# A change to a kernel

A Trainium2 kernel in raw Bass. Each change is traced through the code before it is run; then its result is given, and at the end why.

## The inputs

From the reference program:

~~~python
D_MODEL = 2048
BATCH = 1
SEQ = 256
DEPTH = 2
HEAD_DIM = 128
N_HEADS_A = D_MODEL // HEAD_DIM
N_KV_A = 4
ROT_DIM = HEAD_DIM // 4
IDX_HEADS = 16
IDX_DIM = 64
IDX_ROT = IDX_DIM // 4
TOPK_MAX = 256
N_HEADS_B = D_MODEL // HEAD_DIM
N_KV_B = 4
BLOCK_Q = 128
PLE_DIM = 256
ROPE_THETA = 500000.0
LN_EPS = 1e-5
N_A_LAYERS = DEPTH // 2
N_B_LAYERS = DEPTH - N_A_LAYERS
ALPHA = (2.0 * DEPTH) ** 0.25
BETA = (8.0 * DEPTH) ** -0.25
WIDTH_A = N_HEADS_A * HEAD_DIM
KVW_A = N_KV_A * HEAD_DIM
SPLITS_A = tuple(int(c) for c in np.cumsum([WIDTH_A, KVW_A, KVW_A, WIDTH_A, IDX_HEADS * IDX_DIM, IDX_DIM]))
COLS_A = WIDTH_A + 2 * KVW_A + WIDTH_A + IDX_HEADS * IDX_DIM + IDX_DIM + IDX_HEADS
WIDTH_B = N_HEADS_B * HEAD_DIM
KVW_B = N_KV_B * HEAD_DIM
DEPTH_2 = 1
MIX_WIDTH = D_MODEL
MLA_WIDTH = D_MODEL // 2
HGRN_WIDTH = MIX_WIDTH - MLA_WIDTH
MLA_HEADS = 8
MLA_V_DIM = MLA_WIDTH // MLA_HEADS
MLA_NOPE_DIM = 128
MLA_ROPE_DIM = 64
MLA_Q_RANK = D_MODEL // 4
N_MOD = 6
def setup_inputs(seed=0):
    out = dict(first_inputs(seed))
    for name, value in second_inputs(seed + 1).items():
        if name != "x":
            out[name + "_2"] = value
    return out
def setup_inputs(seed=0):
    import zlib
    import numpy as np
    out = dict(_drawn_inputs(seed))
    spreads = {}
    factors = {'b_mod_2': 3.718,
     'post_mix_g_2': 4.153,
     'pre_mlp_g_2': 4.052,
     'post_mlp_g_2': 4.531,
     'q_norm_g_2': 8.0,
     'kv_norm_g_2': 8.0,
     'hgrn_norm_g_2': 18.612,
     'hgrn_lb_logits_fwd_2': 4.75,
     'hgrn_lb_logits_bwd_2': 4.359}
    for name, (base, spread) in spreads.items():
        noise = np.random.default_rng([zlib.crc32(name.encode()), seed]).standard_normal(out[name].shape)
        drawn = base * np.exp(spread * noise) if base else spread * noise
        out[name] = __import__('jax').numpy.asarray(drawn.astype(out[name].dtype))
    for name, factor in factors.items():
        out[name] = (out[name] * factor).astype(out[name].dtype)
    return out
~~~

## The kernel

This version passes the check below. Parts that the changes do not touch are left out, as marked.

~~~python
from collections import defaultdict, namedtuple
from contextlib import ExitStack
import concourse.bass as bass
from concourse import mybir
F32 = mybir.dt.float32
F32R = mybir.dt.float32r
I32 = mybir.dt.int32
U8 = mybir.dt.uint8
ACT = mybir.ActivationFunctionType
ALU = mybir.AluOpType
AXX = mybir.AxisListType.X
P = 128
RB = 2
# ... lines 14 to 19 left out
GROUP = NH // NKV
# ... lines 21 to 33 left out
RING = 3
# ... lines 35 to 67 left out
    for n, (name, units, mods, kq, width) in enumerate(STAGES):
# ... lines 69 to 82 left out
PLAN = plan()
def raw_plan():
    at, slots, counts, before = 0, [], [], []
    last, n = [-1] * 4, [0] * 4
    for st in PLAN.values():
# ... lines 88 to 96 left out
    return slots, counts, before, sorted((last[k], k) for k in range(4))
RAW_SLOT, RAW_COUNT, RAW_BEFORE, RAW_LAST = raw_plan()
def quarter_at(st, u, j):
    return st.q0[u] + j + LEAD[st.mods[u]][j]
# ... lines 101 to 107 left out
class Lane:
# ... lines 109 to 111 left out
    def at(self, key="step"):
        return self.base.get(key, 0) + self.n[key]
    def did(self, ins):
        ins.then_inc(self.step, 1)
        self.n["step"] += 1
    def sync(self):
        self.eng.wait_ge(self.step, self.at())
    def link(self, ins):
        self.did(ins)
        self.sync()
    def loop(self, count, per, body, first=0):
# ... lines 123 to 153 left out
def crossed(x, half, flip=False):
# ... lines 155 to 178 left out
def memory(nc, ctx, d, out):
# ... lines 180 to 184 left out
    def sem(name):
        return ctx.enter_context(nc.semaphore(name))
    arena = nc.alloc_sbuf_tensor("arena", [P, WORDS], F32)
    base = nc.lookup_mloc(arena).addr
    def at(name, word, shape, dt=F32):
# ... lines 190 to 195 left out
    raw_arena = nc.alloc_sbuf_tensor("raw", [P, 4, 2048], F32)
    raw_base = nc.lookup_mloc(raw_arena).addr
    m.raw = raw_arena
# ... lines 199 to 204 left out
    m.hi, m.lo = sb("w_high", [P, RING, 2048], F32R), sb("w_low", [P, RING, 2048], F32R)
    m.xh, m.xl = sb("x_high", [P, KT, T], F32R), sb("x_low", [P, KT, T], F32R)
# ... lines 207 to 216 left out
    m.st = sb("stats", [P, RB, 4, 6])
    m.mv = sb("mean_var", [P, 2 * RB, 2])
    m.rstd = sb("rstd", [P, 2 * RB])
    m.msq = sb("mean_square", [P, 2 * RB])
    m.x_sq = sb("x_square_sums", [P, RB, 4])
    m.dummy = sb("credit_word", [P, 1])
    m.res = at("residual", 0, [P, RB, D])
# ... lines 224 to 228 left out
    m.x0t = at("x_t", 0, [P, KT, T])
# ... lines 230 to 306 left out
    m.z_pg = at_raw("z_row_post", 2048 * RAW_LAST[0][1], [P, D])
    m.g = ps("products", [P, 4, 512])
    m.t = ps("transposed", [P, 2, 512])
    m.u = ps("aside", [P, 2, 512])
# ... lines 311 to 313 left out
    m.s_landed = [sem(f"quarter_landed_{j}") for j in range(4)]
    m.s_raw_used = sem("raw_used")
    m.s_w_high = sem("w_high")
    m.s_w_used = sem("w_used")
    m.s_x_high_ready = sem("x_high_ready")
    m.s_x_low_ready = sem("x_low_ready")
    m.s_y_ready = sem("y_ready")
# ... lines 321 to 326 stand in the diff
    m.s_rows2_landed = sem("rows2_landed")
    m.s_gain_rows_landed = sem("gain_rows_landed")
    m.s_gain_ones = sem("mod_gain_ones")
    m.s_ple_landed = sem("ple_landed")
    m.s_res_stored = sem("res_stored")
    m.s_out_stored = sem("out_stored")
    m.s_cond_ready = sem("cond_ready")
# ... lines 334 to 343 left out
    m.s_first_rows = sem("first_rows_whole")
# ... lines 345 to 351 left out
    m.s_mlp_done = sem("mlp_done")
# ... lines 353 to 451 left out
ROWS_TWO = ((0, 0), (0, 1), (1, 0), (1, 1), (0, 2), (1, 2), (0, 3), (1, 3))
# ... lines 453 to 472 left out
def sync_program(nc, sp, m, d, out):
    lane = Lane(sp, m.s_pe_step)
    def load_quarter(st, u, j, src):
        at = quarter_at(st, u, j)
        if RAW_BEFORE[at] >= 0:
            sp.wait_ge(m.s_raw_used, RAW_BEFORE[at] + 5)
        k = RAW_SLOT[at]
        sp.dma_start(m.raw[:, k, 0:st.kq * st.width], src).then_inc(m.s_landed[k], 16)
    def load_tile(at, src):
        sp.wait_ge(m.s_raw_used, RAW_BEFORE[at] + 5)
        k = RAW_SLOT[at]
        sp.dma_start(m.raw[:, k, :], src).then_inc(m.s_landed[k], 16)
    def load_unit(name, u, after=()):
        st = PLAN[name]
# ... lines 487 to 493 left out
    def gemm(name, before_tail=None, next_too=True, after=()):
        st = PLAN[name]
# ... lines 496 to 500 left out
                before_tail()
            load_unit(name, 2 * i + 1, after)
            if next_too:
                load_unit(st.next, 0)
        gemm_turns(st, turn, tail)
    def bring(tile, src, s):
# ... lines 507 to 513 stand in the diff
        bring(m.posi[:, 0:RB], d.positions.rearrange("o (r p) -> p (o r)", p=P), m.s_pos_landed)
        bring(m.posi[:, RB:2 * RB], d.positions_2.rearrange("o (r p) -> p (o r)", p=P), m.s_pos_landed)
    bring(m.rot[:], d.rates, m.s_pos_landed)
    bring(m.cond[:], rows(d.c, D), m.s_cond_landed)
    bring(m.const[:], d.consts, m.s_const_landed)
    gemm("a_idx")
    bring(m.h_mask[:], d.level_masks.rearrange("p (a b) -> p a b", a=LEVELS - 1), m.s_h_consts)
    with nc.allow_non_contiguous_dma(reason="128 gains"):
        bring(m.h_ng[:], d.hgrn_g.rearrange("(p o) -> p o", o=1), m.s_h_consts)
    bring(m.m_rg[:, 0:QRANK], rows(d.q_norm_g, QRANK), m.s_h_consts)
    bring(m.m_rg[:, QRANK:], rows(d.kv_norm_g, KVRANK), m.s_h_consts)
    for name in ("a_qkv", "a_gate"):
        gemm(name)
    def x_rows_in():
        sp.wait_ge(m.s_a_done, NKV)
        bring(m.res[:], d.x.rearrange(tokens, p=P), m.s_x_landed)
    def norm_rows(layer):
        def gain():
            if layer:
                sp.wait_ge(m.s_b_done, NKV)
# ... lines 534 to 545 left out
    def c_rows():
        sp.wait_ge(m.s_y_ready, 20)
        sp.wait_ge(m.s_mod_stored, 32)
# ... lines 549 to 551 left out
    sp.wait_ge(m.s_ple_full, 8)
    for dr in range(2):
        bring(m.h_md_in[dr][:], d.spans[:, 9 * P * dr:9 * P * (dr + 1)].rearrange("p (b c) -> p b c", b=9), m.s_h_md_landed)
    sp.wait_ge(m.s_x4_ready, 4)
    bring(m.res_d.rearrange(tokens, p=P), m.res[:], m.s_res_stored)
    def unit_by_unit(name):
        for u in range(1 if name == "c_f" else 0, PLAN[name].units):
            load_unit(name, u)
            if name == "c_f" and u in (1, 2):
                sp.wait_ge(m.s_w_used, 4 * PLAN["c_f"].g0 + 8)
# ... lines 562 to 566 left out
    sp.wait_ge(m.s_m_pmt, 3)
    unit_by_unit("c_oh")
    sp.wait_ge(m.s_h_am, 2 * HH)
    bring(m.cond[:], rows(d.c, D), m.s_cond_landed)
    unit_by_unit("c_om")
    def x_rows():
        sp.wait_ge(m.s_m_done, MH + 2)
        sp.wait_ge(m.s_mod_stored, 48)
        bring(m.x_pg[:], rows(m.mod_d[2 * D:3 * D], D), m.s_gain_rows_landed)
        bring(m.x_g1[:], rows(m.mod_d[4 * D:5 * D], D), m.s_gain_rows_landed)
        sp.wait_ge(m.s_res_stored, 16)
        bring(m.res[:], m.res_d.rearrange(tokens, p=P), m.s_res2_landed)
        bring(m.x_sh[:], rows(m.mod_d[3 * D:4 * D], D), m.s_rows2_landed)
    x_rows()
    mlp = PLAN["mlp"]
    for u in range(mlp.units):
        load_unit("mlp", u)
# ... lines 584 to 593 stand in the diff
               (m.s_m_done, 2), (m.s_ple_free, 1)]
    credits += [(s, 1) for s in m.s_g_free + m.s_t_free]
    for n, (s, k) in enumerate(credits):
        if n:
            pool.wait_ge(credits[n - 1][0], 1)
        nc.gpsimd.memset(m.dummy[:], 0.0).then_inc(s, k)
    pool.wait_ge(m.s_a_ready, 1)
# ... lines 601 to 605 left out
def scalar_program(nc, act, m, d):
    lane = Lane(act, m.s_act_step)
    def high(st, u, js=range(4), aside=None):
        n = st.kq * st.width
        for j in js:
            at = quarter_at(st, u, j)
            act.wait_ge(m.s_landed[RAW_SLOT[at]], 16 * RAW_COUNT[at])
            act.wait_ge(m.s_w_used, 4 * (st.g0 + u) + j + 5 - RING)
            act.activation(m.hi[:, slot(st, u, j), 0:n], m.raw[:, RAW_SLOT[at], 0:n], ACT.Copy).then_inc(m.s_w_high, 1)
# ... lines 615 to 618 left out
    def product(st, i, k):
        act.wait_ge(m.s_w_used, 4 * (st.g0 + 2 * i + k) + 8)
# ... lines 621 to 630 left out
        st = PLAN[name]
# ... lines 632 to 653 left out
    def keep(tile, col, func=ACT.Copy):
        def take(st, i, k):
            src = product(st, i, k)
            act.activation(tile[:, :, bass.ds(col + st.width * (2 * i + k), st.width)], src, func).then_inc(m.s_g_free[k], 1)
# ... lines 658 to 660 left out
    def high_columns(k0, uses):
        for q in range(uses):
            n = lane.n["T"]
            act.wait_ge(m.s_t_full[n % 2], n // 2 + 1)
            act.activation(m.xh[:, k0 + 2 * q:k0 + 2 * q + 2, :], m.t[:, n % 2, :].rearrange("p (k t) -> p k t", k=2), ACT.Copy)\
               .then_inc(m.s_x_high_ready, 1)
            lane.n["T"] += 1
    def head_columns(k0, uses):
        for q in range(uses):
            n = lane.n["T"]
            act.wait_ge(m.s_t_full[n % 2], n // 2 + 1)
            act.activation(m.xh[:, k0 + 2 * q:k0 + 2 * q + 2, :], m.t[:, n % 2, :].rearrange("p (k t) -> p k t", k=2), ACT.Identity, scale=m.h_ng[:])\
               .then_inc(m.s_x_high_ready, 1)
            lane.n["T"] += 1
    def std(first=0, last=RB):
        lane.n["var"] += 1
        act.wait_ge(m.s_var_ready, lane.n["var"])
        act.activation(m.rstd[:, first:last], m.msq[:, first:last], ACT.Sqrt).then_inc(m.s_std_ready, 1)
    def row_high(items, some):
        for i in some:
            rb, c = items[i]
            n = lane.n["T"]
            act.wait_ge(m.s_t_full[n % 2], n // 2 + 1)
# ... lines 684 to 690 stand in the diff
    mod_bias(0, MODS_FIRST)
    act.wait_ge(m.s_cond_landed, 16)
    act.activation(m.cond[:], m.cond[:], ACT.Silu).then_inc(m.s_cond_ready, 1)
    act.wait_ge(m.s_angles_ready, 1)
    act.activation(m.cs[:, 0], m.turns[:], ACT.Sin).then_inc(m.s_sin_ready, 1)
    act.activation(m.cs[:, 1], m.ang[:], ACT.Sin).then_inc(m.s_sin_ready, 1)
    act.wait_ge(m.s_sin_ready, 2)
    gemm("a_idx", keep(m.pa, 5120))
    def index_aside(b):
        if b == KEYS_AT:
            act.wait_ge(m.s_a_ktp, 1)
            act.activation(m.a_ikt[:], m.u[:, 1, 0:T], ACT.Copy).then_inc(m.s_a_k_copied, 1)
# ... lines 703 to 710 left out
        if 0 <= t < IDX_PAIRS:
            act.wait_ge(m.s_a_iqt, t + 1)
            act.activation(m.a_iqt[:, t % 2], m.t[:, 0, 0:T], ACT.Copy).then_inc(m.s_a_iqc, 1)
# ... lines 714 to 720 left out
    def a_scores_aside(b):
        if b == A_KEYS_AT:
            act.wait_ge(m.s_a_ktp, 2)
            act.activation(m.a_kt[:].rearrange("p (a k) t -> p a (k t)", a=2), m.t[:], ACT.Copy).then_inc(m.s_a_k_copied, 1)
        t = b - A_DOTS_AT
        if 0 <= t < PAIRS:
            act.wait_ge(m.s_a_z, t + 1)
            for hh, bank in enumerate((m.t[:, 1], m.u[:, 1])):
                h = HD * (2 * t + hh)
                act.activation(m.pa[:, 0, h:h + HD], bank[:, 0:HD], ACT.Copy, scale=HD ** -0.5).then_inc(m.s_a_zc, 1)
                act.activation(m.a_l1[:, 2 * t + hh], bank[:, HD:3 * HD], ACT.Copy, scale=HD ** -0.5).then_inc(m.s_a_zc, 1)
        t = b - A_DOTS_AT + 1
        if 0 <= t < PAIRS:
            act.wait_ge(m.s_a_qtp, t + 1)
            act.activation(m.a_qt[:, t % 2], m.t[:, 0, :], ACT.Copy).then_inc(m.s_a_qtc, 1)
# ... lines 736 to 740 left out
    def group_high(c, transposed, done):
        act.wait_ge(transposed, c + 1)
        act.activation(m.xh[:, GROUP * c:GROUP * c + GROUP, :].rearrange("p (a k) t -> p a (k t)", a=2), m.pairs[c % 2][:], ACT.Copy).then_inc(done, 1)
    def probs_copied(c):
        for n in range(3):
# ... lines 746 to 749 left out
            act.activation(m.a_pt[c % 2][:, n], m.g[:, i % 4, :], ACT.Copy).then_inc(m.s_a_ptc, 1)
# ... lines 751 to 761 left out
    def norm_and_embed(name_out, name_ple, layer):
        gemm(name_out, nothing, late=3)
        rows_in(name_ple)
        def gate(st, i, k):
            if (layer, 2 * i + k) == (1, 3):
                act.wait_ge(m.s_first_rows, 3)
# ... lines 768 to 797 left out
    def scores_aside(b):
        if b == B_KEYS_AT:
            act.wait_ge(m.s_b_k_t, 1)
            act.activation(m.b_kt[:].rearrange("p (a k) t -> p a (k t)", a=2), m.t[:], ACT.Copy).then_inc(m.s_b_k_copied, 1)
        t = b - B_DOTS_AT
        if 0 <= t < PAIRS:
            act.wait_ge(m.s_b_z, t + 1)
            for hh, bank in enumerate((m.t[:, 1], m.u[:, 1])):
# ... lines 806 to 808 left out
                act.activation(m.b_z11[:, h:h + HD], bank[:, T:384], ACT.Copy, scale=HD ** -0.5).then_inc(m.s_b_zc, 1)
        t = b - B_DOTS_AT + 1
        if 0 <= t < PAIRS:
            act.wait_ge(m.s_b_qtp, t + 1)
            act.activation(m.b_qt[:, t % 2], m.t[:, 0, :], ACT.Copy).then_inc(m.s_b_qtc, 1)
# ... lines 814 to 846 left out
        st = PLAN["ple1"]
# ... lines 848 to 910 left out
    def by_rows(name, first, tile, func, col, slots, ahead):
        st, done = PLAN[name], first
        for u in range(st.units):
            for j in range(4):
                if j == 3:
                    if func == ACT.Silu:
                        slots(8 * (done + u) + 6)
                    for rb in range(RB):
                        if rb == 0:
                            act.wait_ge(m.s_r_done, done + u + 1)
                        else:
                            act.wait_ge(m.s_w_used, 4 * (st.g0 + u) + 8)
                        act.activation(tile[:, rb, col + st.width * u:col + st.width * (u + 1)], m.g[:, rb, 0:st.width], func).then_inc(m.s_r_free[rb], 1)
# ... lines 924 to 931 left out
        st = PLAN[name]
# ... lines 933 to 951 left out
    for q, bank in enumerate((m.u[:, 0], m.u[:, 1], m.g[:, 3])):
        act.wait_ge(m.s_m_pmt, q + 1)
        act.activation(m.xh[:, 2 * q:2 * q + 2, :], bank.rearrange("p (k t) -> p k t", k=2), ACT.Copy).then_inc(m.s_m_pmh, 1)
# ... lines 955 to 960 left out
    act.activation(m.mq[:].rearrange("p r h e -> p (r h) e")[:, :, NOPE + ROPE:], m.ones[:, 0:ROPE].unsqueeze(1).broadcast_to((P, RB * MH, ROPE)),
                   ACT.Copy, scale=0.0).then_inc(m.s_m_pad, 1)
    high_unit("uq", 0, [3])
    for j in range(4):
        act.wait_ge(m.s_w_used, 4 * uq.g0 + 4 + j + 1)
        act.activation(m.mq[:, :, 2 * j:2 * j + 2, 0:NOPE + ROPE],
                       m.g[:, 2 * (j % 2):2 * (j % 2) + 2, 0:384].rearrange("p r (h e) -> p r h e", h=2), ACT.Copy).then_inc(m.s_g_free[j % 2], 1)
# ... lines 968 to 975 left out
    for j in range(4):
        act.wait_ge(m.s_w_used, 4 * ukv.g0 + 4 + j + 1)
        act.activation(m.mkv[:, :, 512 * j:512 * j + 512], m.g[:, 2 * (j % 2):2 * (j % 2) + 2, :], ACT.Copy).then_inc(m.s_g_free[j % 2], 1)
# ... lines 979 to 983 left out
    def mla_slot(n):
        if n == 0:
            act.wait_ge(m.s_m_krt_t, 1)
            act.activation(m.m_krt[:], m.u[:, 1, 0:T], ACT.Copy).then_inc(m.s_m_krt_c, 1)
            for c, bank in enumerate((m.t[:, 0], m.t[:, 1], m.u[:, 0], m.u[:, 1])):
                act.wait_ge(m.s_m_ktp, c + 1)
                act.activation(m.m_ktt[:, 2 * c:2 * c + 2, :], bank.rearrange("p (h t) -> p h t", h=2), ACT.Copy).then_inc(m.s_m_ktc, 1)
        h, odd = divmod(n - MLA_FIRST_SLOT, 2)
        if 0 <= h < MH and not odd:
            act.wait_ge(m.s_m_qtp, h + 1)
            act.activation(m.m_qt[:].rearrange("p a t -> p (a t)"), m.t[:, 0, :], ACT.Copy).then_inc(m.s_m_qtc, 1)
        if 0 <= h - 1 < MH and not odd:
            act.wait_ge(m.s_m_ptp, h)
            act.activation(m.m_pt[:].rearrange("p a t -> p (a t)"), m.u[:, 0, :], ACT.Copy).then_inc(m.s_m_ptc, 1)
        if 0 <= h - 2 < MH and not odd:
            act.wait_ge(m.s_m_ogt, h - 1)
            act.activation(m.xh[:, h - 2, :], m.u[:, 1, T:2 * T], ACT.Copy).then_inc(m.s_m_xh, 1)
# ... lines 1001 to 1008 left out
    for b in range(8):
        u, j = divmod(b, 4)
        for rb in range(RB):
            mla_slot(2 * b + rb)
        if b % 2:
            k = (b // 2) % 2
            act.wait_ge(m.s_w_used, 4 * (oh.g0 + u) + 4 + j + 1)
            act.activation(m.mix[:, :, 512 * (b // 2):512 * (b // 2) + 512], m.g[:, 2 * k:2 * k + 2, :], ACT.Copy).then_inc(m.s_g_free[k], 1)
        st, v = (oh, b + 3) if b + 3 < 8 else (om, b - 5)
# ... lines 1018 to 1030 left out
    def whole(rb):
        std(rb, rb + 1)
        for c in range(4):
            act.wait_ge(m.s_x_added, 4 * rb + c + 1)
            act.activation(m.mix[:, rb, 512 * c:512 * c + 512], m.res[:, rb, 512 * c:512 * c + 512], ACT.Square, accum_out=m.x_sq[:, rb, c:c + 1]).then_inc(m.s_x_sq, 1)
# ... lines 1036 to 1045 left out
    mlp = PLAN["mlp"]
    def mlp_high(q, k, js=range(4)):
        high(mlp, 8 * q + k, js)
    def squares(q, k):
        act.wait_ge(m.s_w_used, 4 * (mlp.g0 + 8 * q + k) + 8)
# ... lines 1051 to 1053 left out
    def u_high(q, k):
        for half in range(2):
            b = (mlp_t0 + half) % 2
            act.wait_ge(m.s_t_full[b], (mlp_t0 + half) // 2 + 4 * q + k + 1)
            act.activation(m.uh[:, 4 * k + 2 * half:4 * k + 2 * half + 2, :], m.t[:, b, :].rearrange("p (k t) -> p k t", k=2), ACT.Copy)\
               .then_inc(m.s_x_high_ready, 1)
    mlp_t0 = lane.n["T"]
    def quarter(q, last):
        for k in range(8):
            if k == 4:
                mlp_high(q, 5, [0])
                u_high(q, 3)
                mlp_high(q, 5, [1, 2])
            elif k < 7 or not last:
                mlp_high(q, k + 1, range(3))
            if k < 4:
                squares(q, k)
            if last and k == 4:
                mod_store(3, MODS_MIXER, MODS_LAST)
            if 1 <= k <= 3:
                u_high(q, k - 1)
            if k < 7 or not last:
# ... lines 1076 to 1082 stand in the diff
    def low(st, u, js=range(4), aside=None):
        n = st.kq * st.width
        for j in js:
            at = quarter_at(st, u, j)
            dve.wait_ge(m.s_w_high, 4 * (st.g0 + u) + j + 1)
            r = slot(st, u, j)
            dve.tensor_tensor(m.lo[:, r, 0:n], m.raw[:, RAW_SLOT[at], 0:n], m.hi[:, r, 0:n].bitcast(F32), ALU.subtract).then_inc(m.s_raw_used, 1)
# ... lines 1090 to 1092 left out
            if aside:
                aside(j)
    def low_unit(name, u, js=range(4), aside=None):
        low(PLAN[name], u, js, aside)
    def mod_tile(tile, at):
        dve.wait_ge(m.s_landed[RAW_SLOT[at]], 16 * RAW_COUNT[at])
        w = m.raw[:, RAW_SLOT[at], :]
        stt(w, w, 1.0, m.cond[:], ALU.mult, ALU.mult, accum_out=m.modc[:, tile:tile + 1]).then_inc(m.s_raw_used, 1)
# ... lines 1101 to 1109 left out
    def product_done(st, i, k):
        dve.wait_ge(m.s_w_used, 4 * (st.g0 + 2 * i + k) + 8)
    def gemm(name, take=None, next_too=True, late=0, aside=None):
        st = PLAN[name]
# ... lines 1114 to 1135 left out
    def low_columns(k0, uses):
        for q in range(uses):
            n = lane.n["T"]
            dve.wait_ge(m.s_x_high_ready, lane.n["xh"] + 1)
# ... lines 1140 to 1144 left out
    def head_columns(k0, uses):
        for q in range(uses):
            n = lane.n["T"]
            dve.wait_ge(m.s_x_high_ready, lane.n["xh"] + 1)
# ... lines 1149 to 1154 left out
        st = PLAN[name]
# ... lines 1156 to 1158 left out
    def rope(x, heads, half, rates, rb, tmp, out=None):
# ... lines 1160 to 1162 left out
        by = [tmp[:, c, 0:heads * 2 * half].rearrange("p (h a e) -> p h a e", h=heads, a=2) for c in range(2)]
# ... lines 1164 to 1168 left out
    def inverse_std(first=0, last=RB):
        lane.n["std"] += 1
        dve.wait_ge(m.s_std_ready, lane.n["std"])
        lane.link(dve.reciprocal(m.rstd[:, first:last], m.rstd[:, first:last]))
    def row_low(items, i):
        rb, c = items[i]
        n = lane.n["T"]
        dve.wait_ge(m.s_x_high_ready, lane.n["xh"] + 1)
# ... lines 1177 to 1181 left out
    def spread(n_chunks):
        for rb in range(RB):
            lane.did(dve.bn_aggr(m.mv[:, rb, :], m.st[:, rb, 0:n_chunks, :]))
        lane.sync()
    def mean_square():
        mean, var = m.mv[:, 0:RB, 0], m.mv[:, 0:RB, 1]
        lane.link(dve.tensor_tensor(m.msq[:, 0:RB], mean, mean, ALU.mult))
        stt(m.msq[:, 0:RB], m.msq[:, 0:RB], RMS_EPS, var, ALU.add, ALU.add).then_inc(m.s_var_ready, 1)
    def row_mean_square(rb):
        mean, var = m.mv[:, rb, 0:1], m.mv[:, rb, 1:2]
        lane.link(dve.tensor_tensor(m.msq[:, rb:rb + 1], mean, mean, ALU.mult))
        stt(m.msq[:, rb:rb + 1], m.msq[:, rb:rb + 1], RMS_EPS, var, ALU.add, ALU.add).then_inc(m.s_var_ready, 1)
    def chunk(c):
        return slice(512 * c, 512 * c + 512)
# ... lines 1196 to 1213 left out
        normalise(1, 3)
        row_low(ROWS_TWO, 7)
    def arriving(normalise, following):
        for c in range(4):
            normalise(c)
            if c in (0, 3):
# ... lines 1220 to 1226 stand in the diff
        lane.n["xh"] += 1
        low_unit("a_idx", 0, [c])
    dve.wait_ge(m.s_pos_landed, 48)
    lane.link(dve.tensor_copy(m.posf[:], m.posi[:]))
    na = ROT_A + ROT_I
    for rb in range(RB):
        lane.did(dve.tensor_scalar(m.ang[:, rb, 0:na], m.rot[:, 0:na], m.posf[:, rb:rb + 1], None, ALU.mult))
        lane.did(dve.tensor_scalar(m.ang[:, rb, na:], m.rot[:, na:], m.posf[:, RB + rb:RB + rb + 1], None, ALU.mult))
    lane.sync()
    lane.link(dve.tensor_scalar(m.turns[:], m.ang[:], 0.15915494309189535, ROUND, ALU.mult, ALU.add))
    lane.link(dve.tensor_scalar(m.turns[:], m.turns[:], ROUND, None, ALU.subtract))
    for part in (TWO_PI_HI, TWO_PI_MID, TWO_PI_LO):
        lane.link(stt(m.ang[:], m.turns[:], -part, m.ang[:], ALU.mult, ALU.add))
    lane.link(dve.tensor_scalar(m.ang[:], m.ang[:], -3.1415925, 3.1415925, ALU.max, ALU.min))
    lane.link(stt(m.turns[:], m.ang[:], -1.0, m.ang[:], ALU.mult, ALU.max))
    dve.tensor_scalar(m.turns[:], m.turns[:], -1.0, 1.5707963267948966, ALU.mult, ALU.add).then_inc(m.s_angles_ready, 1)
# ... lines 1243 to 1246 left out
    for rb in range(RB):
# ... lines 1248 to 1281 left out
    for rb in range(RB):
# ... lines 1283 to 1288 left out
        for lg, first, last in ((lg0, 0, P), (lg1, P, 384)):
# ... lines 1290 to 1297 left out
    def head_low(bank, h):
        xl, xh = (x[:, bass.ds(h, 1), :].rearrange("p k t -> p (k t)") for x in (m.xl, m.xh))
        return dve.tensor_tensor(xl, m.t[:, bank, T:2 * T], xh.bitcast(F32), ALU.subtract)
    def group_low(c, high_ready, done):
        dve.wait_ge(high_ready, c + 1)
        xl, xh = (x[:, GROUP * c:GROUP * c + GROUP, :].rearrange("p (a k) t -> p a (k t)", a=2) for x in (m.xl, m.xh))
        dve.tensor_tensor(xl, m.pairs[c % 2][:], xh.bitcast(F32), ALU.subtract).then_inc(done, 1)
# ... lines 1305 to 1326 left out
    def norm_and_embed(name_out, name_ple, layer):
        def add(st, i, k):
# ... lines 1329 to 1334 left out
            stt(m.res[:, :, chunk(u)], m.res[:, :, chunk(u)], ALPHA, m.g[:, 2 * k:2 * k + 2, :], ALU.mult, ALU.add).then_inc(m.s_g_free[k], 1)
# ... lines 1336 to 1338 left out
        gemm(name_out, add, late=3)
# ... lines 1340 to 1343 left out
        def shifted(rb, c):
            x = m.res[:, rb, chunk(c)]
            stt(x, x, m.rstd[:, rb:rb + 1], m.row_b[:, chunk(c)], ALU.mult, ALU.add).then_inc(m.s_y_ready, 1)
# ... lines 1347 to 1350 left out
        def whole(rb):
            x = m.res[:, rb, chunk(3)]
            if rb == 0:
                dve.wait_ge(m.s_first_rows, 1 + layer)
                lane.link(stt(x, x, ALPHA, m.g[:, 2, :], ALU.mult, ALU.add))
            else:
                product_done(st_out, 1, 1)
                stt(x, x, ALPHA, m.g[:, 3, :], ALU.mult, ALU.add).then_inc(m.s_g_free[1], 1)
                dve.wait_ge(m.s_g_free[1], st_out.s0 // 2 + 3)
            lane.link(dve.bn_stats(m.st[:, rb, 3, :], x))
            lane.link(dve.bn_aggr(m.mv[:, rb, :], m.st[:, rb, 0:4, :]))
            dve.tensor_scalar(m.msq[:, rb:rb + 1], m.mv[:, rb, 1:2], LN_EPS, None, ALU.add).then_inc(m.s_var_ready, 1)
# ... lines 1363 to 1527 left out
    def decayed(h, group):
        dve.wait_ge(m.s_h_ex, 4 * h + 2 * group + 2)
        for l in range(4):
            half = P >> (4 * group + l)
# ... lines 1532 to 1611 left out
    for q, bank in enumerate((m.u[:, 0], m.u[:, 1], m.g[:, 3])):
# ... lines 1613 to 1635 left out
    for rb in range(RB):
# ... lines 1637 to 1654 left out
    for rb in range(RB):
# ... lines 1656 to 1662 left out
    def mla_slot(n):
# ... lines 1664 to 1678 left out
        if 0 <= h - 2 < MH and not odd:
            c = h - 2
            dve.wait_ge(m.s_m_xh, c + 1)
            dve.tensor_tensor(m.xl[:, c, :], m.u[:, 1, T:2 * T], m.xh[:, c, :].bitcast(F32), ALU.subtract).then_inc(m.s_m_done, 1)
# ... lines 1683 to 1690 left out
    def add_mix(b):
        k = b % 2
        dve.wait_ge(m.s_w_used, 4 * om.g0 + 4 + b + 1)
        x = m.mix[:, :, chunk(b % 4)]
        dve.tensor_tensor(x, x, m.g[:, 2 * k:2 * k + 2, :], ALU.add).then_inc(m.s_g_free[k], 1)
        dve.wait_ge(m.s_g_free[k], (om.s0 + b) // 2 + 2)
# ... lines 1697 to 1699 left out
    def add_row(b, rb):
# ... lines 1701 to 1705 left out
        else:
            dve.wait_ge(m.s_w_used, 4 * om.g0 + 4 + b + 1)
            dve.tensor_tensor(x, x, m.g[:, 2 * k + 1, :], ALU.add).then_inc(m.s_g_free[k], 1)
            dve.wait_ge(m.s_g_free[k], (om.s0 + b) // 2 + 2)
# ... lines 1710 to 1713 left out
    for k in range(2):
        dve.wait_ge(m.s_g_free[k], om.s0 // 2 + 1)
# ... lines 1716 to 1735 left out
    def whole(rb):
# ... lines 1737 to 1742 left out
        for c in range(4):
            x = m.res[:, rb, chunk(c)]
            stt(x, m.mix[:, rb, chunk(c)], m.rstd[:, rb:rb + 1], x, ALU.mult, ALU.add).then_inc(m.s_x_added, 1)
    def second(rb):
        dve.wait_ge(m.s_x_sq, 4 * rb + 4)
        lane.link(dve.tensor_reduce(m.msq[:, rb:rb + 1], m.x_sq[:, rb, :], AXX, ALU.add))
        dve.tensor_scalar(m.msq[:, rb:rb + 1], m.msq[:, rb:rb + 1], 1.0 / D, RMS_EPS, ALU.mult, ALU.add).then_inc(m.s_var_ready, 1)
        inverse_std(rb, rb + 1)
    def mlp_normed(rb, c):
        o = m.mix[:, rb, chunk(c)]
        lane.link(stt(o, m.res[:, rb, chunk(c)], m.rstd[:, rb:rb + 1], m.x_g1[:, chunk(c)], ALU.mult, ALU.mult))
        dve.tensor_tensor(o, o, m.x_sh[:, chunk(c)], ALU.add).then_inc(m.s_y_ready, 1)
# ... lines 1755 to 1789 left out
    mlp = PLAN["mlp"]
    dve.wait_ge(m.s_cond_ready, 2)
    t0, x0 = lane.n["T"], lane.n["xh"]
    def hidden_low(q, k):
        for half in range(2):
            b = (t0 + half) % 2
            dve.wait_ge(m.s_x_high_ready, x0 + 8 * q + 2 * k + half + 1)
# ... lines 1797 to 1799 left out
    def hidden_quarter(q, last):
        for k in range(8):
            if k == 4:
                low(mlp, 8 * q + 5, [0])
                hidden_low(q, 3)
                low(mlp, 8 * q + 5, [1, 2])
            elif k < 7 or not last:
                low(mlp, 8 * q + k + 1, range(3))
            if last and k == 3:
                mod_rows(3, MODS_MIXER, MODS_LAST)
            if 1 <= k <= 3:
                hidden_low(q, k - 1)
            if k < 7 or not last:
                low(mlp, 8 * q + k + 1, [3])
            if k >= 4:
                if last and k == 7:
                    dve.wait_ge(m.s_rows2_landed, 64)
# ... lines 1817 to 1822 stand in the diff
                ins = dve.tensor_tensor(y, y, products, ALU.add) if q else dve.tensor_copy(y, products)
                ins.then_inc(m.s_g_free[k % 2], 1)
                if last:
                    dve.wait_ge(m.s_g_free[k % 2], mlp.s0 // 2 + 4 * q + k // 2 + 2)
                    for rb in range(RB):
                        lane.did(dve.bn_stats(m.st[:, rb, k - 4, :], m.y[:, rb, chunk(k - 4)]))
    def gain_chunk(c):
        y = m.y[:, :, chunk(c)]
# ... lines 1831 to 1850 stand in the diff
                a, w = slice(P * rb, P * rb + P), (slot(st, u, j), slice(st.width * kk, st.width * kk + st.width))
                bank = m.g[:, 2 * pair + rb, 0:st.width]
                parts = ((xh, m.hi), (xh, m.lo), (xl, m.hi))
                for n, (x, wt) in enumerate(parts):
# ... lines 1855 to 1866 stand in the diff
    def unit(st, u, half_s, pair, xh=m.xh, xl=m.xl, aside=None):
        pe.wait_ge(m.s_g_free[pair], half_s + 1)
        for j in range(4):
            quarter(st, u, j, pair, 4 * j, j == 0, j == 3, xh, xl)
# ... lines 1871 to 1888 stand in the diff
        def pair(i, first=None):
            for k in range(2):
                if first and k == 0:
                    first(st)
                elif last and 2 * i + k == st.units - 1:
                    last(st, 2 * i + k, st.s0 // 2 + i, k, aside and (lambda j: aside(4 * (2 * i + k) + j)))
                else:
                    unit(st, 2 * i + k, st.s0 // 2 + i, k, aside=aside and (lambda j: aside(4 * (2 * i + k) + j)))
                if after:
                    after(2 * i + k)
        for i in range(st.units // 2):
            pair(i, None if i else first)
# ... lines 1901 to 1921 left out
    def arriving(x, y_total, per_chunk):
        def go(st):
            n, y = lane.n["T"], lane.n["y"]
            pe.wait_ge(m.s_g_free[0], st.s0 // 2 + 1)
# ... lines 1926 to 1937 left out
    def rows_arriving(x, items):
# ... lines 1939 to 1946 left out
        def begin():
# ... lines 1948 to 1950 left out
        def go(st):
            if n is None:
                begin()
            pe.wait_ge(m.s_g_free[0], st.s0 // 2 + 1)
            for i, (rb, c) in enumerate(items):
                pe.wait_ge(m.s_t_free[(n + i) % 2], (n + i) // 2 + 2)
                pe.wait_ge(m.s_raw_used, quarter_at(st, 0, c) + 5)
                ins = half(st, 0, c, m.g[:, rb], rb, 4 * c, c == 0, c == 3, (lambda: turn(i + 1)) if i + 1 < len(items) else None, 1 if i < 2 else 2)
                if (1 - rb, c) in items[:i]:
                    ins.then_inc(m.s_w_used, 1)
            lane.n["y"] += len(items)
        return begin, go
    def columns_split():
        n = lane.n["T"]
        for b in range(2):
            pe.wait_ge(m.s_t_free[b], (n + 1 - b) // 2 + 1)
    def pieces(dst, src, n, sem):
        for a in range(n):
            ins = pe.transpose(dst(a), src(a), m.ident)
# ... lines 1970 to 1978 stand in the diff
        for kv in range(NKV):
            for rb in range(RB):
                c = T * (kv % 2) + P * rb
                ins = pe.transpose(banks[:, kv // 2, c:c + P], src[:, rb, col0 + HD * kv:col0 + HD * kv + HD], m.ident)
        return ins
    def index_aside(b):
# ... lines 1985 to 2031 left out
    def probs_transposed(c):
        pe.wait_ge(m.s_a_p, 2 * GROUP * (c + 1))
        lg0, lg1 = logits(m, c)
        for n, (lg, first) in enumerate(((lg0, 0), (lg1, 0), (lg1, P))):
            i = 3 * c + n
            if i < 4:
                pe.wait_ge(m.s_g_free[i // 2], (gate.s0 + gate.units) // 2 + 1)
# ... lines 2039 to 2080 left out
    def norm_and_embed(name_out, name_ple, layer, first, last=None):
        begin, go = rows_arriving(m.res, ROWS_TWO)
# ... lines 2083 to 2104 left out
    def scores_aside(b):
        if b == B_KEYS_AT:
            for k in range(2):
                pe.wait_ge(m.s_g_free[k], (kvq.s0 + kvq.units) // 2 + 1)
# ... lines 2109 to 2129 left out
        first, second = m.b_sp[c], m.b_sp2[c]
# ... lines 2131 to 2158 left out
    begin, go = rows_arriving(m.c_h, ROWS_TWO)
# ... lines 2160 to 2251 left out
    def by_rows(name, first, slots):
        st = PLAN[name]
        for u in range(st.units):
            for j in range(4):
                pe.wait_ge(m.s_raw_used, quarter_at(st, u, j) + 5)
                for rb in range(RB):
# ... lines 2258 to 2260 left out
                    if rb:
                        ins.then_inc(m.s_w_used, 1)
# ... lines 2263 to 2270 left out
    for q, bank in enumerate((m.u[:, 0], m.u[:, 1], m.g[:, 3])):
# ... lines 2272 to 2276 left out
    for rb in range(RB):
# ... lines 2278 to 2286 left out
    for st, x0 in ((uq, 0), (ukv, 4)):
        for j in range(4):
# ... lines 2289 to 2292 left out
            pe.wait_ge(m.s_g_free[j % 2], (st.s0 + j) // 2 + 1)
# ... lines 2294 to 2304 left out
    def mla_slot(n):
        if n == 0:
            pe.wait_ge(m.s_m_ready, 1)
            pe.wait_ge(m.s_m_pad, 1)
            for k in range(2):
                pe.wait_ge(m.s_g_free[k], (ukv.s0 + 4) // 2 + 1)
# ... lines 2311 to 2348 left out
    for b in range(8):
        u, j = divmod(b, 4)
        k = (b // 2) % 2
        if b % 2 == 0:
            pe.wait_ge(m.s_g_free[k], (oh.s0 + b // 2) // 2 + 1)
        pe.wait_ge(m.s_raw_used, quarter_at(oh, u, j) + 5)
        for rb in range(RB):
            ins = half(oh, u, j, m.g[:, 2 * k + rb], rb, 8 + 4 * (b % 2), b % 2 == 0, b % 2 == 1)
            if rb:
                ins.then_inc(m.s_w_used, 1)
            mla_slot(2 * b + rb)
    rest = list(range(16, MLA_FIRST_SLOT + 2 * MH + 4))
    for b in range(6):
        u, j = divmod(b, 4)
        k = j % 2
        pe.wait_ge(m.s_g_free[k], (om.s0 + b) // 2 + 1)
        if j == 0:
            pe.wait_ge(m.s_m_done, 4 + 4 * u + 2)
        pe.wait_ge(m.s_raw_used, quarter_at(om, u, j) + 5)
        for rb in range(RB):
            ins = half(om, u, j, m.g[:, 2 * k + rb], rb, 4 * u, True, True)
            if rb:
                ins.then_inc(m.s_w_used, 1)
            if rest:
                mla_slot(rest.pop(0))
    for rb in range(RB):
        for j in range(2, 4):
            pe.wait_ge(m.s_g_free[j % 2], (om.s0 + 4 + j) // 2 + 1)
            pe.wait_ge(m.s_raw_used, quarter_at(om, 1, j) + 5)
            half(om, 1, j, m.g[:, 2 * (j % 2) + rb], rb, 4, True, True).then_inc(m.s_w_used if rb else m.s_om_rows, 1)
    mlp = PLAN["mlp"]
    _, first = rows_arriving(m.mix, ROWS_THREE)
    t0 = lane.n["T"] + 8
    def hidden_columns(q, k):
        pe.wait_ge(m.s_g_free[k % 2], mlp.s0 // 2 + 4 * q + k // 2 + 2)
        for half in range(2):
            b = (t0 + half) % 2
            pe.wait_ge(m.s_t_free[b], (t0 + half) // 2 + 4 * q + k + 1)
            blocks(b, lambda kt, rb: m.ur[:, k % 2, rb, T * half + P * kt:T * half + P * kt + P])
    def hidden_quarter(q, first=None, last=False):
        for k in range(8):
            xs = (m.xh, m.xl) if k < 4 else (m.uh, m.ul)
            if first and k == 0:
                first(mlp)
            elif k == 4:
                pe.wait_ge(m.s_g_free[0], mlp.s0 // 2 + 4 * q + 3)
                for j in range(4):
                    if j == 2:
                        hidden_columns(q, 3)
# ... lines 2398 to 2403 stand in the diff
                hidden_columns(q, k - 1)
            if last and k == 3:
                mod_turn(MODS_MIXER, MODS_LAST)
    for q in range(4):
        hidden_quarter(q, None if q else first, q == 3)
def shape_constants():
    import numpy as np
# ... lines 2411 to 2413 left out
    def inverse(base, half):
        return 1.0 / np.float32(base) ** (np.arange(half, dtype=np.float32) / np.float32(half))
# ... lines 2416 to 2421 left out
    def level(l):
        half = P >> l
# ... lines 2424 to 2426 left out
    for n, pair in enumerate(order):
# ... lines 2428 to 2475 left out
    d.x_t, d.p_t = a["x_t"], a["p_t"]
# ... lines 2477 to 2510 left out
~~~

## The check

Each version is built for the chip and then run in the instruction-level simulator with its race detector on. The run must end, and the outputs must be finite and agree with the reference within bounds. A version can fail by a data race, a semaphore race, a deadlock, NaN or inf, wrong values, a read of memory that it has not written, or a refusal by the build. The simulator fills memory that was never written with NaN and refuses most reads of bytes that still belong to an earlier tile.

## Change 1, to the kernel above

~~~diff
--- before.py
+++ after.py
@@ -321,6 +321,8 @@
     m.s_const_landed = sem("const_landed")
     m.s_cond_landed = sem("cond_landed")
     m.s_xt_landed = [sem(f"x_t_landed_{c}") for c in range(4)]
+    m.s_first_x = sem("first_x_landed")
+    m.s_first_w = sem("first_weights_landed")
     m.s_x_landed = sem("x_landed")
     m.s_pos_landed = sem("pos_landed")
     m.s_rows_landed = sem("rows_landed")
@@ -507,7 +509,12 @@
         sp.dma_start(tile, src).then_inc(s, 16)
     tokens = "(r p) n -> p r n"
     a_idx = PLAN["a_idx"]
-    for j in range(4):
+    h = 2 * a_idx.width
+    bring(m.x0t[:, 0:2, :], d.x_t[:, 0:2, :], m.s_first_x)
+    bring(m.raw[:, RAW_SLOT[0], 0:h], d.w["a_idx"][0, 0][:, 0:h], m.s_first_w)
+    bring(m.x0t[:, 2:4, :], d.x_t[:, 2:4, :], m.s_xt_landed[0])
+    bring(m.raw[:, RAW_SLOT[0], h:2 * h], d.w["a_idx"][0, 0][:, h:2 * h], m.s_landed[RAW_SLOT[0]])
+    for j in range(1, 4):
         bring(m.x0t[:, 4 * j:4 * j + 4, :], d.x_t[:, 4 * j:4 * j + 4, :], m.s_xt_landed[j])
         load_quarter(a_idx, 0, j, d.w["a_idx"][0, j])
     with nc.allow_non_contiguous_dma(reason="512 positions"):
@@ -584,10 +591,11 @@
     sp.wait_ge(m.s_raw_used, RAW_LAST[0][0] + 5)
     sp.wait_ge(m.s_mod_stored, 64)
     bring(m.z_pg[:], rows(m.mod_d[5 * D:6 * D], D), m.s_rows2_landed)
-    for c in range(4):
-        sp.wait_ge(m.s_mlp_done, RB * c + RB)
-        bring(out.rearrange(tokens, p=P)[:, :, 512 * c:512 * c + 512], m.res[:, :, 512 * c:512 * c + 512], m.s_out_stored)
-    sp.wait_ge(m.s_out_stored, 64)
+    for rb in range(RB):
+        for c in range(4):
+            sp.wait_ge(m.s_mlp_done, 4 * rb + c + 1)
+            bring(out.rearrange(tokens, p=P)[:, rb, 512 * c:512 * c + 512], m.res[:, rb, 512 * c:512 * c + 512], m.s_out_stored)
+    sp.wait_ge(m.s_out_stored, 16 * 4 * RB)
 def pool_program(nc, pool, m, d):
     lane = Lane(pool, m.s_pool_step)
     credits = [(m.s_raw_used, 4), (m.s_w_used, 4), (m.s_mod_stored, 16),
@@ -684,7 +692,16 @@
             act.activation(m.xh[:, 4 * c:4 * c + 4, P * rb:P * rb + P], m.t[:, n % 2, :].rearrange("p (k t) -> p k t", k=4), ACT.Copy)\
                .then_inc(m.s_x_high_ready, 1)
             lane.n["T"] += 1
-    for c in range(4):
+    h = 2 * PLAN["a_idx"].width
+    act.wait_ge(m.s_first_x, 16)
+    act.activation(m.xh[:, 0:2, :], m.x0t[:, 0:2, :], ACT.Copy).then_inc(m.s_first_x, 1)
+    act.wait_ge(m.s_first_w, 16)
+    act.activation(m.hi[:, 0, 0:h], m.raw[:, RAW_SLOT[0], 0:h], ACT.Copy).then_inc(m.s_first_w, 1)
+    act.wait_ge(m.s_xt_landed[0], 16)
+    act.activation(m.xh[:, 2:4, :], m.x0t[:, 2:4, :], ACT.Copy).then_inc(m.s_x_high_ready, 1)
+    act.wait_ge(m.s_landed[RAW_SLOT[0]], 16)
+    act.activation(m.hi[:, 0, h:2 * h], m.raw[:, RAW_SLOT[0], h:2 * h], ACT.Copy).then_inc(m.s_w_high, 1)
+    for c in range(1, 4):
         act.wait_ge(m.s_xt_landed[c], 16)
         act.activation(m.xh[:, 4 * c:4 * c + 4, :], m.x0t[:, 4 * c:4 * c + 4, :], ACT.Copy).then_inc(m.s_x_high_ready, 1)
         high_unit("a_idx", 0, [c])
@@ -1076,7 +1093,8 @@
                 mlp_high(q, k + 1, [3])
     for q in range(4):
         quarter(q, q == 3)
-    std()
+    for rb in range(RB):
+        std(rb, rb + 1)
 def vector_program(nc, dve, m, d):
     lane = Lane(dve, m.s_dve_step)
     stt = dve.scalar_tensor_tensor
@@ -1220,7 +1238,17 @@
                 low_unit(following, 0, [3 if c else 2])
             low_columns(4 * c, 2)
     dve.memset(m.grow[:], 1.0).then_inc(m.s_gain_ones, 1)
-    for c in range(4):
+    h = 2 * PLAN["a_idx"].width
+    dve.wait_ge(m.s_first_x, 17)
+    dve.tensor_tensor(m.xl[:, 0:2, :], m.x0t[:, 0:2, :], m.xh[:, 0:2, :].bitcast(F32), ALU.subtract).then_inc(m.s_first_x, 1)
+    dve.wait_ge(m.s_first_w, 17)
+    dve.tensor_tensor(m.lo[:, 0, 0:h], m.raw[:, RAW_SLOT[0], 0:h], m.hi[:, 0, 0:h].bitcast(F32), ALU.subtract).then_inc(m.s_first_w, 1)
+    dve.wait_ge(m.s_x_high_ready, 1)
+    dve.tensor_tensor(m.xl[:, 2:4, :], m.x0t[:, 2:4, :], m.xh[:, 2:4, :].bitcast(F32), ALU.subtract).then_inc(m.s_x_low_ready, 1)
+    lane.n["xh"] += 1
+    dve.wait_ge(m.s_w_high, 1)
+    dve.tensor_tensor(m.lo[:, 0, h:2 * h], m.raw[:, RAW_SLOT[0], h:2 * h], m.hi[:, 0, h:2 * h].bitcast(F32), ALU.subtract).then_inc(m.s_raw_used, 1)
+    for c in range(1, 4):
         k = slice(4 * c, 4 * c + 4)
         dve.wait_ge(m.s_x_high_ready, c + 1)
         dve.tensor_tensor(m.xl[:, k, :], m.x0t[:, k, :], m.xh[:, k, :].bitcast(F32), ALU.subtract).then_inc(m.s_x_low_ready, 1)
@@ -1817,6 +1845,7 @@
                     lane.sync()
                     for c in range(3):
                         gain_chunk(c)
+                    return
                 dve.wait_ge(m.s_w_used, 4 * (mlp.g0 + 8 * q + k) + 8)
                 y = m.y[:, :, chunk(k - 4)]
                 products = m.g[:, 2 * (k % 2):2 * (k % 2) + 2, :]
@@ -1831,20 +1860,29 @@
         lane.did(dve.tensor_tensor(y, y, m.z_pg[:, chunk(c)].unsqueeze(1).broadcast_to((P, RB, 512)), ALU.mult))
     for q in range(4):
         hidden_quarter(q, q == 3)
-    lane.sync()
-    spread(4)
-    mean_square()
-    gain_chunk(3)
-    inverse_std()
-    for c in range(4):
-        for rb in range(RB):
+    for rb in range(RB):
+        y = m.y[:, rb, chunk(3)]
+        if rb == 0:
+            dve.wait_ge(m.s_first_rows, 4)
+        else:
+            dve.wait_ge(m.s_w_used, 4 * (mlp.g0 + mlp.units) + 4)
+        lane.link(dve.tensor_tensor(y, y, m.g[:, 2 + rb, :], ALU.add))
+        lane.link(dve.bn_stats(m.st[:, rb, 3, :], y))
+        lane.link(dve.bn_aggr(m.mv[:, rb, :], m.st[:, rb, 0:4, :]))
+        row_mean_square(rb)
+        lane.did(dve.tensor_tensor(y, y, m.z_pg[:, chunk(3)], ALU.mult))
+        inverse_std(rb, rb + 1)
+        for c in range(4):
             x = m.res[:, rb, chunk(c)]
             stt(x, m.y[:, rb, chunk(c)], m.rstd[:, rb:rb + 1], x, ALU.mult, ALU.add).then_inc(m.s_mlp_done, 1)
 def tensor_program(nc, pe, m, d):
     lane = Lane(pe, m.s_pe_step)
-    def quarter(st, u, j, pair, x0, first, last, xh=m.xh, xl=m.xl, middle=None):
-        pe.wait_ge(m.s_raw_used, quarter_at(st, u, j) + 5)
+    def quarter(st, u, j, pair, x0, first, last, xh=m.xh, xl=m.xl, middle=None, whole=True):
+        if whole:
+            pe.wait_ge(m.s_raw_used, quarter_at(st, u, j) + 5)
         for kk in range(st.kq):
+            if not whole and kk == st.kq // 2:
+                pe.wait_ge(m.s_raw_used, quarter_at(st, u, j) + 5)
             if middle and kk == st.kq // 2:
                 middle()
             for rb in range(RB):
@@ -1855,12 +1893,12 @@
                     ins = pe.matmul(bank, x[:, x0 + kk, a], wt[(slice(None),) + w],
                                     start=first and kk == 0 and n == 0, stop=last and kk == st.kq - 1 and n == 2)
         ins.then_inc(m.s_w_used, 1)
-    def half(st, u, j, bank, rb, x0, first, last, middle=None, at=1):
+    def half(st, u, j, bank, rb, x0, first, last, middle=None, at=1, xh=m.xh, xl=m.xl):
         for kk in range(st.kq):
             if middle and kk == at:
                 middle()
             w = (slot(st, u, j), slice(st.width * kk, st.width * kk + st.width))
-            for n, (x, wt) in enumerate(((m.xh, m.hi), (m.xh, m.lo), (m.xl, m.hi))):
+            for n, (x, wt) in enumerate(((xh, m.hi), (xh, m.lo), (xl, m.hi))):
                 ins = pe.matmul(bank[:, 0:st.width], x[:, x0 + kk, P * rb:P * rb + P], wt[(slice(None),) + w],
                                 start=first and kk == 0 and n == 0, stop=last and kk == st.kq - 1 and n == 2)
         return ins
@@ -1871,18 +1909,18 @@
             if aside:
                 aside(j)
     def row_by_row(begin):
-        def last(st, u, half_s, pair, aside):
+        def last(st, u, half_s, pair, aside, xh=m.xh, xl=m.xl):
             pe.wait_ge(m.s_g_free[pair], half_s + 1)
             for j in range(2):
-                quarter(st, u, j, pair, 4 * j, j == 0, False)
+                quarter(st, u, j, pair, 4 * j, j == 0, False, xh, xl)
             for j in range(2, 4):
                 pe.wait_ge(m.s_raw_used, quarter_at(st, u, j) + 5)
-                ins = half(st, u, j, m.g[:, 2 * pair], 0, 4 * j, False, j == 3)
+                ins = half(st, u, j, m.g[:, 2 * pair], 0, 4 * j, False, j == 3, xh=xh, xl=xl)
                 if aside:
                     aside(j)
             ins.then_inc(m.s_first_rows, 1)
-            half(st, u, 2, m.g[:, 2 * pair + 1], 1, 8, False, False).then_inc(m.s_w_used, 1)
-            half(st, u, 3, m.g[:, 2 * pair + 1], 1, 12, False, True, begin).then_inc(m.s_w_used, 1)
+            half(st, u, 2, m.g[:, 2 * pair + 1], 1, 8, False, False, xh=xh, xl=xl).then_inc(m.s_w_used, 1)
+            half(st, u, 3, m.g[:, 2 * pair + 1], 1, 12, False, True, begin, xh=xh, xl=xl).then_inc(m.s_w_used, 1)
         return last
     def gemm(name, after=None, first=None, aside=None, last=None):
         st = PLAN[name]
@@ -1970,9 +2008,12 @@
         ins.then_inc(sem, 1)
     def first_columns(st):
         pe.wait_ge(m.s_g_free[0], st.s0 // 2 + 1)
+        pe.wait_ge(m.s_first_x, 18)
+        pe.wait_ge(m.s_first_w, 18)
         for j in range(4):
-            pe.wait_ge(m.s_x_low_ready, j + 1)
-            quarter(st, 0, j, 0, 4 * j, j == 0, j == 3)
+            if j:
+                pe.wait_ge(m.s_x_low_ready, j + 1)
+            quarter(st, 0, j, 0, 4 * j, j == 0, j == 3, middle=None if j else (lambda: pe.wait_ge(m.s_x_low_ready, 1)), whole=j > 0)
     gemm("a_idx", None, first_columns)
     pe.wait_ge(m.s_const_landed, 16)
     def keys(src, col0, banks):
@@ -2398,6 +2439,8 @@
                     for half in range(2):
                         pe.wait_ge(m.s_t_free[(t0 + half) % 2], (t0 + half) // 2 + 4 * q + j + 2)
                     quarter(mlp, 8 * q + 4, j, 0, 4 * j, j == 0, j == 3, m.uh, m.ul)
+            elif last and k == 7:
+                row_by_row(None)(mlp, 8 * q + k, mlp.s0 // 2 + 4 * q + k // 2, k % 2, None, *xs)
             else:
                 unit(mlp, 8 * q + k, mlp.s0 // 2 + 4 * q + k // 2, k % 2, *xs)
             if 1 <= k <= 3:
~~~

### Trace

1. Hunks in order.
- memory: two new semaphores, `s_first_x` and `s_first_w`.
- sync head: quarter 0 of `x0t` and of the raw weights is split into two DMAs each, with `h = 2 * a_idx.width`; j runs 1 to 3.
- sync tail: `out` is stored per (rb, c), and `s_out_stored` is awaited at 128.
- scalar head: four half copies into `xh` and `hi` slot 0.
- scalar tail: two `std(rb, rb + 1)` calls.
- vector head: four half subtractions into `xl` and `lo` slot 0.
- vector `hidden_quarter`: `return` at k == 7 of the last q.
- vector tail: a per-row ending that reads banks 2 and 3 of `m.g`.
- tensor: `quarter` gains `whole`; `half` and `row_by_row` gain `xh`, `xl`; `first_columns` has new waits; the last mlp unit uses `row_by_row`.

2. Do the split loads cover quarter 0? PE addresses x at `4*j + kk`, and `x0t` moves four columns per j, so kq is 4. Weights for kk lie at `width*kk`, so `0:h` is kk 0, 1 and `h:2*h` is kk 2, 3. `x0t[:, 0:2]` and `x0t[:, 2:4]` match. The source was already a two-dimensional quarter for `m.raw[:, k, 0:kq*width]`, so slicing its columns is legal. All bytes are written, each half under its own semaphore.

3. Semaphore arithmetic of `s_first_x`. The DMA gives 16; ACT waits 16, then adds 1; DVE waits 17, then adds 1; PE waits 18. Could another increment satisfy a wait? ACT's +1 cannot exist before 16, nor DVE's before 17, so each threshold has one set of contributors. `s_first_w` runs the same chain. The Trainium skill wants a DMA semaphore to be zero at its first DMA use and the full 16 awaited; both hold here, with the engine increments following.

4. Counted semaphores at the head. `s_x_high_ready`: the second half of columns gives 1, then c = 1, 2, 3 give 2, 3, 4; DVE waits 1, then c + 1. `lane.n["xh"]` gets one explicit increment and three in the loop: 4. `s_x_low_ready` reaches 4. `s_w_high` goes 1, then 2 to 4 through `high_unit`. `s_raw_used` is credit 4, then 5 on the second-half subtraction. `s_landed[RAW_SLOT[0]]` gets its usual 16. Totals are unchanged.

5. ACT no longer waits `s_w_used` for quarter 0. The old threshold was 0 + 0 + 5 - 3 = 2, under the pool's credit of 4, before any use of slot 0. For c = 1, 2, 3 the thresholds are 3, 4, 5; the last reuses slot 0 and needs PE's quarter 0. That quarter needs `s_first_x`, `s_first_w`, `s_raw_used` 5 and `s_x_low_ready` 1, all produced before ACT's c = 3 and DVE's c = 3. There is no cycle.

6. PE on quarter 0. kk 0 and 1 read `xh`, `xl` columns 0, 1 and `hi`, `lo` bytes `0:h`, after 18 on both semaphores. At kk == 2, `whole` is False, so PE waits `quarter_at + 5`, then `middle` waits `s_x_low_ready` 1. Both cover the second halves: `s_raw_used` follows the `lo` write, which waited `s_w_high`. The old loop loaded this unit with no other tile between, consistent with position 0.

7. Could SP refill raw slot 0 while DVE still reads its first half? The refill waits on `s_raw_used`, whose increment rides on the second-half subtraction. The first-half one is earlier on the same engine. The Trainium skill gives VectorE a strict FIFO; its warning concerns visibility of a write to a following read, whereas this is a completed read before a later increment. ACT's own first-half read is bound through `s_first_w` 17. No overlap.

8. The last mlp unit on PE: q = 3, k = 7, u = 31, pair 1. `last` waits `s_g_free[1]` at `half_s + 1`, the same value `unit` used, met by the k = 5 evacuation. Quarters 0 and 1 write banks 2 and 3 with `uh`, `ul`; then row 0 takes j = 2, 3 (x0 8, 12) into bank 2 and raises `s_first_rows`; row 1 does the same in bank 3. `s_w_used` gets 1 + 1 + 1 + 1 = 4. `begin` None makes `middle` None, and `aside` None is tested. Positional `*xs` lands on `xh, xl`.

9. Does holding slots for j = 2 and 3 jam the ring? ACT's j = 3 copy needs `4*(g0+31) + 5`, that is, quarter 0 used, which PE has already reported. j = 2 and j = 3 take different slots of three. No further quarter follows, so nothing waits on their late release.

10. `s_first_rows` equal to 4: printed waits are `1 + layer` (1, 2) and 3 at layer 1's gate. The mlp's increment is then the fourth. Some `gemm` calls that pass `last` are in left-out lines; the printed counts fit 4.

11. DVE tail. The row 1 wait is `4*(g0+units)+4`; the old one was `4*(g0+31)+8`, equal for 32 units (four quarters of eight). Row 0 reads bank 2 after PE's last write there, while PE writes bank 3: different banks, so no collision. `y` chunk 3 was last written at q = 2, k = 7 with an `s_g_free[1]` increment that PE awaited before later units; `s_first_rows` closes that through PE.

12. Same-engine order in the tail. The y add, `bn_stats` and `bn_aggr` are each `link`ed. Chunks 0 to 2 of `st` were `did` before the `lane.sync()` at k == 7. The in-place multiply by `z_pg[:, chunk(3)]` follows the synced `bn_stats`, and `z_pg` landed under `s_rows2_landed` 64, waited before the `return`. `inverse_std` links the reciprocal, so its wait also covers the multiply and the earlier `gain_chunk` writes. Only then does `stt` read `y` and `rstd`.

13. Does anything want the lost k == 7 `s_g_free[1]` increment? Only DVE's own wait did, and that is skipped with it. `gain_chunk(3)` is replaced row by row. Var counts: two `row_mean_square` increments meet two ACT `std` calls; two `s_std_ready` meet two `inverse_std`. The columns of `msq` and `rstd` are distinct per row.

14. Output. DVE raises `s_mlp_done` in order rb, then c: values 1 to 8. SP waits `4*rb + c + 1` and stores exactly that piece; eight stores give 128 = 16·4·2.

15. Operands: each new DVE op has at most one PSUM input and writes SBUF. Two more semaphores join a total that cannot be formed from the printed lines.

16. Weighing: no fault was found. The riskiest new access is DVE's read of bank 2 while PE fills bank 3, closed by `ins.then_inc(m.s_first_rows, 1)` with the wait for 4. What remains open is the hidden count of `s_first_rows` and the number of semaphores. The forecast is a pass.

Verdict before the run: it passes the check (chance of passing: 87 in 100).

### Result

The version failed with a semaphore race.

~~~text
SemaphoreRace: DVE (I-3250) increments semaphore 104:raw_used from 4 to 5 and is not ordered after Pool (I-1128)'s wait for it >= 1, which can be met by Pool (I-1127) (incremented it to 4) and also by this update: on hardware the wait may pass after either.
~~~

## Trying a fix

Pool `I-1127` raises `raw_used` to 4, the first credit; `I-1128` then waits for at least 1, before Pool gives the `s_w_used` credit. DVE's increment from 4 to 5 matches the new second-half subtraction into `m.lo[:, 0, h:2 * h]`. Its `s_w_high` 1 used to come through `high`, whose wait for `s_w_used` 0 + 0 + 5 - 3 = 2 placed DVE after that credit and so after Pool's wait. The hand-written ACT copies dropped it; step 5 judged it only as slot protection. Now DVE depends only on loads and ACT, neither behind Pool. A repair can order DVE's increment after Pool's wait or its credit. Restoring ACT's wait before the `s_w_high` increment suffices; PE's `s_w_used` increments already follow `s_g_free[0]`.

~~~diff
--- before.py
+++ after.py
@@ -701,4 +701,5 @@
     act.activation(m.xh[:, 2:4, :], m.x0t[:, 2:4, :], ACT.Copy).then_inc(m.s_x_high_ready, 1)
     act.wait_ge(m.s_landed[RAW_SLOT[0]], 16)
+    act.wait_ge(m.s_w_used, 5 - RING)
     act.activation(m.hi[:, 0, h:2 * h], m.raw[:, RAW_SLOT[0], h:2 * h], ACT.Copy).then_inc(m.s_w_high, 1)
     for c in range(1, 4):
~~~

The chain becomes Pool's wait, the `s_w_used` credit, ACT's wait for 2, `s_w_high` 1, then DVE's `raw_used` 5, which closes the race. PE's first `s_w_used` increment needs `raw_used` 5, hence comes after the restored wait, and Pool's credits need nothing from ACT, so no deadlock appears. No count or space changes. The remaining risk is a second fault in the new row-by-row ending, chiefly the hidden count of `s_first_rows`. Chance of passing: 86 in 100.

The patched version passed the check.

The pass confirms that ACT's restored wait removes the reported race and that no further fault shows under the check; the patched version was not run on a chip. It cures the fault with a true order, at the price that ACT's second-half `hi` copy cannot start before the `s_w_used` credit. A `raw_used` wait for 4 on DVE before its increment could also have served. No run tested the row-by-row ending alone.

## Why change 1 failed

The rule comes from the detector's reading of a wait for at least a count: an increment that it did not count, but by which it can also be met, must be ordered after the wait, or after the increments that it counted. Before the change, quarter 0 went through `high`, where `4 * (st.g0 + u) + j + 5 - RING` gave that order as a by-product of guarding the slot. The body of `high_unit` and the plan that gives `a_idx` its `g0` are in left-out lines, so that quarter 0 waited there for 2 is inferred from the printed calls.

A chip would likely be unharmed (not run): if DVE's 1 met Pool's wait, the next `memset` would only write 0.0 to `m.dummy` again and give the `s_w_used` credit a little early, and the printed PE and SP waits still need totals of at least 5, which include the credit.

The trace in hindsight. Step 5 went wrong. It noticed the deleted wait, "ACT no longer waits `s_w_used` for quarter 0", and closed it because the threshold 2 was "under the pool's credit of 4, before any use of slot 0". That a wait already met by a start credit can still order something was not considered. Step 4 likewise recorded "`s_raw_used` is credit 4, then 5" as a matter of totals, without asking what orders the two increments or who waits between them.

The printed `pool.wait_ge(credits[n - 1][0], 1)` would have shown it: at n = 1 that wait is on `s_raw_used` with threshold 1, and walking back from the new DVE increment through `s_w_high`, the two new semaphores and the landing semaphores never meets Pool. Step 3 asked the right question, which increments could satisfy a wait, but only for the two new semaphores. Step 16's "no fault was found" rests on these gaps, and its list of what remained open left out the start credits.

The two points that step 16 did leave open, the count of `s_first_rows` and the number of semaphores, raised no fault when the patched version ran. The thresholds 3, 4, 5 for c = 1, 2, 3 in step 5 and the 128 for the stores in step 14 hold.

To carry over. When a change drops a wait, even one that a start credit already satisfies, check what that wait ordered. For each increment in the rewritten code, list the waits on its semaphore that do not count it, the credit loop's own included, and find the chain that puts the increment after such a wait or after the increments that the wait counted.
